# A change to a kernel

A Trainium2 kernel in Tile. Each change is traced through the code before it is run; then its result is given, and at the end why.

## The inputs

From the reference program:

~~~python
D_MODEL = 1024
BATCH = 1
SEQ = 256
DEPTH = 2
N_MIXERS = 2
N_HEADS = 8
HEAD_DIM = D_MODEL // N_HEADS
ATTN_WIDTH = N_HEADS * HEAD_DIM
BLOCK = 256
TOPK_BLOCKS = 3
QUERY_CHUNK = 32
CONV_WIDTH = 3
D_FF = int(math.ceil((8 * D_MODEL / 3) / 256) * 256)
N_ATTN_LAYERS = (DEPTH + 1) // 2
N_CONV_LAYERS = DEPTH // 2
EPS = 1e-6
kernel_name = "hybrid_moba_shortconv_adaln"
_drawn_inputs = setup_inputs
def setup_inputs(seed: int = 0) -> dict:
    key = jax.random.key(seed)
    ks = jax.random.split(key, 16)
    f32 = jnp.float32
    nrm = lambda k, shape, s: (jax.random.normal(k, shape, f32) * s)
    return {
        "x": nrm(ks[0], (BATCH, SEQ, D_MODEL), 1.0),
        "c": nrm(ks[1], (BATCH, D_MODEL), 1.0),
        "w_ada": nrm(ks[2], (DEPTH, D_MODEL, 6 * D_MODEL), 0.5 * D_MODEL ** -0.5),
        "b_ada": nrm(ks[3], (DEPTH, 6 * D_MODEL), 0.02),
        "norm_mix": 1.0 + nrm(ks[4], (DEPTH, D_MODEL), 0.02),
        "norm_ffn": 1.0 + nrm(ks[5], (DEPTH, D_MODEL), 0.02),
        "w_qkv": nrm(ks[6], (N_ATTN_LAYERS, D_MODEL, 3 * ATTN_WIDTH), D_MODEL ** -0.5),
        "w_o": nrm(ks[7], (N_ATTN_LAYERS, ATTN_WIDTH, D_MODEL), ATTN_WIDTH ** -0.5),
        "q_gain": 1.0 + nrm(ks[8], (N_ATTN_LAYERS, HEAD_DIM), 0.02),
        "k_gain": 1.0 + nrm(ks[9], (N_ATTN_LAYERS, HEAD_DIM), 0.02),
        "w_in": nrm(ks[10], (N_CONV_LAYERS, D_MODEL, 3 * D_MODEL), D_MODEL ** -0.5),
        "conv_w": nrm(ks[11], (N_CONV_LAYERS, CONV_WIDTH, D_MODEL), CONV_WIDTH ** -0.5),
        "w_out": nrm(ks[12], (N_CONV_LAYERS, D_MODEL, D_MODEL), D_MODEL ** -0.5),
        "w_gate_up": nrm(ks[13], (DEPTH, D_MODEL, 2 * D_FF), D_MODEL ** -0.5),
        "w_down": nrm(ks[14], (DEPTH, D_FF, D_MODEL), D_FF ** -0.5),
    }
def setup_inputs(seed=0):
    import zlib
    import numpy as np
    out = dict(_drawn_inputs(seed))
    spreads = {}
    factors = {'norm_mix': 4.619, 'norm_ffn': 6.491, 'q_gain': 8.0, 'k_gain': 8.0}
    for name, (base, spread) in spreads.items():
        noise = np.random.default_rng([zlib.crc32(name.encode()), seed]).standard_normal(out[name].shape)
        drawn = base * np.exp(spread * noise) if base else spread * noise
        out[name] = __import__('jax').numpy.asarray(drawn.astype(out[name].dtype))
    for name, factor in factors.items():
        out[name] = (out[name] * factor).astype(out[name].dtype)
    return out
~~~

## The kernel

This version passes the check below.

~~~python
from contextlib import ExitStack
import concourse.bass as bass
import concourse.tile as tile
from concourse import mybir
from concourse._compat import with_exitstack
from concourse.masks import make_identity
F32 = mybir.dt.float32
F32R = mybir.dt.float32r
AF = mybir.ActivationFunctionType
ALU = mybir.AluOpType
AX = mybir.AxisListType
P = 128
S = 256
D = 1024
KD = D // P
H = 8
HD = 128
DEPTH = 2
D_FF = 2816
KF = D_FF // P
CW = 256
EPS = 1e-6
MASKED = -1e30
SH_M, SC_M, G_M, SH_F, SC_F, G_F = range(6)
@with_exitstack
def trunk_kernel(ctx: ExitStack, tc: tile.TileContext, x, c, w_ada, b_ada, norm_mix, norm_ffn, w_qkv, w_o,
                 q_gain, k_gain, w_in, conv_w, w_out, w_gate_up, w_down, out):
    nc = tc.nc
    const = ctx.enter_context(tc.tile_pool(name="const", bufs=1))
    wpool = ctx.enter_context(tc.tile_pool(name="wpool", bufs=1))
    act = ctx.enter_context(tc.tile_pool(name="act", bufs=1))
    tmp = ctx.enter_context(tc.tile_pool(name="tmp", bufs=2))
    psum = ctx.enter_context(tc.tile_pool(name="psum", bufs=1, space=bass.MemoryType.PSUM))
    def ps_gemm(name):
        return psum.tile([P, 2, CW], F32, tag="gemm", name=name, bufs=4)
    def ps_misc(name):
        return psum.tile([P, 512], F32, tag="misc", name=name, bufs=2)
    def ps_alt(name):
        return psum.tile([P, 512], F32, tag="alt", name=name, bufs=2)
    crow = const.tile([KD, P], F32, name="crow")
    nc.sync.dma_start(crow, c[0].rearrange("(j p) -> j p", p=P))
    ident = const.tile([P, P], F32, name="ident")
    make_identity(nc, ident)
    one = const.tile([P, 1], F32, name="one")
    nc.vector.memset(one, 1.0)
    inv_d = const.tile([P, 1], F32, name="inv_d")
    nc.vector.memset(inv_d, 1.0 / D)
    eps = const.tile([P, 1], F32, name="eps")
    nc.vector.memset(eps, EPS)
    causal = const.tile([P, P], F32, name="causal")
    nc.gpsimd.memset(causal, 0.0)
    nc.gpsimd.affine_select(out=causal, in_=causal, pattern=[[-1, P]], compare_op=ALU.is_ge, fill=MASKED, base=0,
                            channel_multiplier=1)
    mask_r = const.tile([P, P], F32R, name="mask_r")
    ident_r = const.tile([P, P], F32R, name="ident_r")
    def columns(rows, n, name):
        dst = const.tile([P, n], F32, name=name)
        ps = ps_misc(name + "_ps")
        nc.tensor.transpose(ps[:, :n], rows[:n], ident[:n, :n])
        nc.vector.tensor_copy(dst, ps[:, :n])
        return dst
    c_ps = ps_misc("c_ps")
    nc.tensor.transpose(c_ps[:, :KD], crow, ident[:KD, :KD])
    sc = const.tile([P, KD], F32, name="sc")
    nc.scalar.activation(sc, c_ps[:, :KD], AF.Silu)
    def load(src, nk, ncol, name):
        wf = wpool.tile([P, 8, CW], F32, tag="wf", name=name, bufs=5)
        flat = wf.rearrange("p k c -> p (k c)")[:, :nk * ncol].rearrange("p (k c) -> p k c", c=ncol)
        nc.sync.dma_start(flat, src.rearrange("(k p) c -> p k c", p=P))
        return flat
    def prep(src, nk, name):
        wf = load(src, nk, CW, "wf_" + name)
        wh = wpool.tile([P, 8, CW], F32R, tag="wh", name="wh_" + name, bufs=3)
        wl = wpool.tile([P, 8, CW], F32R, tag="wl", name="wl_" + name, bufs=3)
        split_w(wf, wh, wl, nk)
        return wh, wl
    def split_w(wf, wh, wl, nk):
        half = nk // 2
        for a, b in ((0, half), (half, nk)):
            nc.scalar.activation(wh[:, a:b], wf[:, a:b], AF.Copy)
            nc.vector.tensor_sub(wl[:, a:b], wf[:, a:b], wh[:, a:b].bitcast(F32))
    mod = const.tile([P, DEPTH * 48], F32, name="mod")
    acc_of = {}
    def ada_piece(l, part, i):
        w = load(w_ada[l, i * 256:(i + 1) * 256, part * D:(part + 1) * D], 2, D, f"wa_{l}_{part}_{i}")
        if i == 0:
            acc_of[l, part] = tmp.tile([P, D], F32, tag="acc", name=f"acc_{l}_{part}")
        acc = acc_of[l, part]
        for kk in range(2):
            k = 2 * i + kk
            if k == 0:
                nc.vector.tensor_scalar(acc, w[:, kk], sc[:, k:k + 1], None, op0=ALU.mult)
            else:
                nc.vector.scalar_tensor_tensor(acc, w[:, kk], sc[:, k:k + 1], acc, op0=ALU.mult, op1=ALU.add)
        if i == 3:
            ps = ps_misc(f"mod_ps_{l}_{part}")
            for j in range(KD):
                nc.tensor.matmul(ps[:, j:j + 1], acc[:, j * P:(j + 1) * P], one, start=True, stop=True)
            col = l * 48 + part * KD
            nc.vector.tensor_add(mod[:, col:col + KD], ps[:, :KD], b_cols[:, col:col + KD])
            if part in (SC_M, SC_F):
                g = v_cols[:, (0 if part == SC_M else 16) + l * KD:][:, :KD]
                nc.vector.scalar_tensor_tensor(mod[:, col:col + KD], mod[:, col:col + KD], 1.0, g,
                                               op0=ALU.add, op1=ALU.mult)
    def mcol(l, part, k):
        i = l * 48 + part * KD + k
        return mod[:, i:i + 1]
    def ada_block(part, b):
        return load(w_ada[0, :, part * D + b * CW:][:, :CW], KD, CW, f"wa0_{part}_{b}")
    first = ada_block(SC_M, 0)
    brow = const.tile([DEPTH * 48, P], F32, name="brow")
    nc.sync.dma_start(brow, b_ada.rearrange("l (j p) -> (l j) p", p=P))
    vrow = const.tile([58, P], F32, name="vrow")
    nc.sync.dma_start(vrow[0:16], norm_mix.rearrange("l (j p) -> (l j) p", p=P))
    nc.sync.dma_start(vrow[16:32], norm_ffn.rearrange("l (j p) -> (l j) p", p=P))
    nc.sync.dma_start(vrow[32:56], conv_w[0].rearrange("w (j p) -> (w j) p", p=P))
    nc.sync.dma_start(vrow[56:57], q_gain)
    nc.sync.dma_start(vrow[57:58], k_gain)
    x_tok = act.tile([P, 2, D], F32, tag="zh", name="x_tok")
    nc.sync.dma_start(x_tok, x[0].rearrange("(t p) d -> p t d", p=P))
    nc.vector.tensor_copy(mask_r, causal)
    nc.vector.tensor_copy(ident_r, ident)
    b_cols = columns(brow, DEPTH * 48, "b_cols")
    v_cols = columns(vrow, 58, "v_cols")
    qg = const.tile([P, 1], F32, name="qg")
    nc.vector.tensor_scalar(qg, v_cols[:, 56:57], HD ** -0.5, None, op0=ALU.mult)
    kg = v_cols[:, 57:58]
    def conv_col(j, k):
        return v_cols[:, 32 + j * KD + k:][:, :1]
    chunks = []
    def add(key, src, nk=KD):
        chunks.append(("w", key, src, nk))
    def ada(l, part):
        return [("a", l, part, i) for i in range(4)]
    def mix(adas, ws):
        done = 0
        for i, w in enumerate(ws):
            chunks.append(w)
            want = (len(adas) * (i + 1)) // len(ws)
            chunks.extend(adas[done:want])
            done = want
    def w(key, src, nk=KD):
        return ("w", key, src, nk)
    qkv = []
    for n, t in ((1, "k"), (2, "v")):
        for j in range(4):
            qkv.append(w((t, j), w_qkv[0][:, n * D + j * CW:][:, :CW]))
    mix(ada(0, G_M) + ada(0, SH_F) + ada(0, SC_F), qkv + [w(("o", j), w_o[0][:, j * CW:][:, :CW]) for j in range(4)])
    def ffn_chunks(l):
        gu, dn = [], []
        for j in range(KF // 2):
            gu.append(w(("g", l, j), w_gate_up[l][:, j * CW:][:, :CW]))
            gu.append(w(("u", l, j), w_gate_up[l][:, D_FF + j * CW:][:, :CW]))
        for j in range(4):
            for i, (a, n) in enumerate(((0, 8), (8, 8), (16, 6))):
                dn.append(w(("d", l, j, i), w_down[l][a * P:(a + n) * P, j * CW:(j + 1) * CW], n))
        return gu, dn
    gu, dn = ffn_chunks(0)
    mix(ada(0, G_F) + ada(1, SH_M) + ada(1, SC_M), gu)
    mix(ada(1, G_M), dn)
    cin = []
    for j in range(4):
        for n, t in ((1, "cg"), (2, "cu"), (0, "cb")):
            cin.append(w((t, j), w_in[0][:, n * D + j * CW:][:, :CW]))
    mix(ada(1, SH_F) + ada(1, SC_F), cin + [w(("co", j), w_out[0][:, j * CW:][:, :CW]) for j in range(4)])
    gu, dn = ffn_chunks(1)
    mix(ada(1, G_F), gu)
    mix([], dn)
    ready = {}
    pos = [0]
    order = [i for i, ch in enumerate(chunks) if ch[0] == "w"]
    place = {chunks[i][1]: n for n, i in enumerate(order)}
    AHEAD = 2
    def produce(upto):
        while pos[0] < len(chunks) and pos[0] <= upto:
            ch = chunks[pos[0]]
            if ch[0] == "a":
                ada_piece(*ch[1:])
            else:
                ready[ch[1]] = prep(ch[2], ch[3], "_".join(map(str, ch[1])))
            pos[0] += 1
    def get(key):
        n = place[key]
        produce(order[min(n + AHEAD, len(order) - 1)])
        return ready.pop(key)
    def mm3(ps, lhs, rhs, first, last):
        (ah, al), (bh, bl) = lhs, rhs
        nc.tensor.matmul(ps, ah, bh, start=first, stop=False, skip_group_check=True)
        nc.tensor.matmul(ps, ah, bl, start=False, stop=False, skip_group_check=True)
        nc.tensor.matmul(ps, al, bh, start=False, stop=last, skip_group_check=True)
    def feat_gemm(parts, xs, nk):
        xh, xl = xs
        for k in range(nk):
            for ps, (wh, wl) in parts:
                for o in range(2):
                    cs = slice(o * P, (o + 1) * P)
                    mm3(ps[:, o], (wh[:, k, cs], wl[:, k, cs]), (xh[:, k], xl[:, k]),
                        k == 0 and o == 0, k == nk - 1)
    def tok_gemm(parts, xs, nk):
        xh, xl = xs
        for k in range(nk):
            for ps, (wh, wl) in parts:
                for t in range(2):
                    ts = slice(t * P, (t + 1) * P)
                    mm3(ps[:, t], (xh[:, k, ts], xl[:, k, ts]), (wh[:, k], wl[:, k]),
                        k == 0 and t == 0, k == nk - 1)
    def new_pair(tag, name, nk):
        return (act.tile([P, nk, S], F32R, tag=tag + "h", name=name + "h"),
                act.tile([P, nk, S], F32R, tag=tag + "l", name=name + "l"))
    xT = act.tile([P, KD, S], F32, name="xT")
    def rstd_rows(r, name):
        ps = ps_misc(name)
        for t in range(2):
            nc.tensor.transpose(ps[:, t * P:(t + 1) * P], r[:, t:t + 1].to_broadcast([P, P]), ident)
        return ps[:, :S]
    def modulated_tile(hs, l, sh, scl, rows, k, name):
        t = tmp.tile([P, S], F32, tag="t", name="t_" + name, bufs=3)
        nc.vector.scalar_tensor_tensor(t, xT[:, k], mcol(l, scl, k), rows, op0=ALU.mult, op1=ALU.mult)
        nc.scalar.activation(hs[0][:, k], t, AF.Identity, bias=mcol(l, sh, k))
        nc.vector.scalar_tensor_tensor(hs[1][:, k], t, mcol(l, sh, k), hs[0][:, k].bitcast(F32),
                                       op0=ALU.add, op1=ALU.subtract)
    def modulated(l, sh, scl, rows, name):
        hs = new_pair("h", name, KD)
        for k in range(KD):
            modulated_tile(hs, l, sh, scl, rows, k, f"{name}_{k}")
        return hs
    class Norm:
        def __init__(self, name):
            self.name, self.n = name, 0
        def take(self, k):
            sq = tmp.tile([P, S], F32, tag="sq", name=f"sq_{self.name}_{k}", bufs=3)
            nc.scalar.activation(sq, xT[:, k], AF.Square)
            if self.n == 0:
                self.sum = sq
            elif self.n < KD - 1:
                s = tmp.tile([P, S], F32, tag="ssum", name=f"ss_{self.name}_{k}")
                nc.gpsimd.tensor_tensor(s, self.sum, sq, op=ALU.add)
                self.sum = s
            else:
                self.last = sq
            self.n += 1
        def rows(self):
            ps = ps_misc("ms_" + self.name)
            for t in range(2):
                ts = slice(t * P, (t + 1) * P)
                nc.tensor.matmul(ps[:, t:t + 1], self.sum[:, ts], inv_d, start=True, stop=False)
                nc.tensor.matmul(ps[:, t:t + 1], self.last[:, ts], inv_d, start=False, stop=True)
            sd = tmp.tile([P, 2], F32, tag="sd", name="sd_" + self.name)
            nc.scalar.activation(sd, ps[:, :2], AF.Sqrt, bias=eps)
            r = tmp.tile([P, 2], F32, tag="rs", name="rs_" + self.name)
            nc.vector.reciprocal(r, sd)
            return rstd_rows(r, "rr_" + self.name)
    def residual(ps, l, gate, k):
        nc.vector.scalar_tensor_tensor(xT[:, k], ps, mcol(l, gate, k), xT[:, k], op0=ALU.mult, op1=ALU.add)
    def out_proj(keys, xs, l, gate, done):
        for j, ks in enumerate(keys):
            pss = [psum.tile([P, S], F32, tag="gemm", name=f"op_{ks[0][0]}_{l}_{j}_{o}", bufs=4) for o in range(2)]
            base = 0
            total = sum(nk for _, nk in ks)
            for key, nk in ks:
                wh, wl = get(key)
                for o in range(2):
                    cs = slice(o * P, (o + 1) * P)
                    for k in range(nk):
                        mm3(pss[o], (wh[:, k, cs], wl[:, k, cs]), (xs[0][:, base + k], xs[1][:, base + k]),
                            base + k == 0, base + k == total - 1)
                base += nk
            for o in range(2):
                residual(pss[o], l, gate, 2 * j + o)
                done(2 * j + o)
    def split(dst, k, src, name, psum_src=False):
        nc.scalar.activation(dst[0][:, k], src, AF.Copy)
        nc.vector.tensor_sub(dst[1][:, k], src, dst[0][:, k].bitcast(F32))
    def ffn(l, rows, done):
        hs = modulated(l, SH_F, SC_F, rows, f"f{l}")
        av = new_pair("a", f"a{l}", KF)
        for j in range(KF // 2):
            pg, pu = ps_gemm(f"pg_{l}_{j}"), ps_gemm(f"pu_{l}_{j}")
            if j == 0:
                feat_gemm([(pg, get(("g", l, j))), (pu, get(("u", l, j)))], hs, KD)
            else:
                feat_gemm([(pg, get(("g", l, j)))], hs, KD)
                feat_gemm([(pu, get(("u", l, j)))], hs, KD)
            s = tmp.tile([P, 2, S], F32, tag="s", name=f"s_{l}_{j}")
            nc.scalar.activation(s, pg, AF.Silu)
            a = tmp.tile([P, 2, S], F32, tag="a", name=f"a_{l}_{j}")
            nc.vector.tensor_mul(a, s, pu)
            split(av, slice(2 * j, 2 * j + 2), a, f"{l}_{j}")
        out_proj([[(("d", l, j, i), n) for i, n in enumerate((8, 8, 6))] for j in range(4)], av, l, G_F, done)
    def mod_block(ps, part, b):
        col = part * KD + 2 * b
        m = mod[:, col:col + 2]
        nc.vector.tensor_add(m, ps, b_cols[:, col:col + 2])
        if part == SC_M:
            nc.vector.scalar_tensor_tensor(m, m, 1.0, v_cols[:, 2 * b:2 * b + 2], op0=ALU.add, op1=ALU.mult)
    def on_vector(part, b, w):
        acc = tmp.tile([P, 2, P], F32, tag="t", name=f"acc_{part}_{b}", bufs=3)
        for k in range(KD):
            for o in range(2):
                wo = w[:, k, o * P:(o + 1) * P]
                if k == 0:
                    nc.vector.tensor_scalar(acc[:, o], wo, sc[:, k:k + 1], None, op0=ALU.mult)
                else:
                    nc.vector.scalar_tensor_tensor(acc[:, o], wo, sc[:, k:k + 1], acc[:, o], op0=ALU.mult, op1=ALU.add)
        ps = ps_misc(f"mod_ps_{part}_{b}")
        for o in range(2):
            nc.tensor.matmul(ps[:, o:o + 1], acc[:, o], one, start=True, stop=True)
        mod_block(ps[:, :2], part, b)
    def on_tensor(part, b, w):
        ps = ps_alt(f"mod_ps_{part}_{b}")
        for k in range(KD):
            nc.tensor.matmul(ps[:, :CW], sc[:, k:k + 1].to_broadcast([P, P]), w[:, k], start=k == 0, stop=k == KD - 1)
        cols = tmp.tile([P, 2], F32, tag="mx", name=f"cols_{part}_{b}")
        for o in range(2):
            diag = tmp.tile([P, P], F32, tag="sqh", name=f"diag_{part}_{b}_{o}")
            nc.vector.scalar_tensor_tensor(diag, ps[:, o * P:(o + 1) * P], 1.0, ident, op0=ALU.mult, op1=ALU.mult,
                                           accum_out=cols[:, o:o + 1])
        mod_block(cols, part, b)
    def x_features(b):
        ps = ps_alt(f"xT_ps_{b}")
        for kk in range(2):
            for t in range(2):
                nc.tensor.transpose(ps[:, kk * S + t * P:][:, :P], x_tok[:, t, (2 * b + kk) * P:][:, :P], ident)
        nc.scalar.activation(xT[:, 2 * b:2 * b + 2], ps.rearrange("p (k s) -> p k s", s=S), AF.Copy)
    hs = new_pair("h", "m0", KD)
    pqs = [ps_gemm(f"pq_{j}") for j in range(4)]
    on_tensor(SC_M, 0, first)
    ssq = const.tile([P, 2], F32, name="ssq0")
    for t in range(2):
        sq = tmp.tile([P, D], F32, tag="acc", name=f"sq0_{t}")
        nc.scalar.activation(sq, x_tok[:, t], AF.Square, accum_out=ssq[:, t:t + 1])
    std = const.tile([P, 2], F32, name="std0")
    nc.scalar.activation(std, ssq, AF.Sqrt, bias=eps, scale=1.0 / D)
    rstd0 = const.tile([P, 2], F32, name="rstd0")
    nc.vector.reciprocal(rstd0, std)
    x_features(0)
    rows0 = rstd_rows(rstd0, "rr_0")
    on_tensor(SH_M, 0, ada_block(SH_M, 0))
    for b in range(4):
        wf = load(w_qkv[0][b * CW:(b + 1) * CW, 0:D], 2, D, f"wf_q_{b}")
        wh = wpool.tile([P, 8, CW], F32R, tag="wh", name=f"wh_q_{b}", bufs=3)
        wl = wpool.tile([P, 8, CW], F32R, tag="wl", name=f"wl_q_{b}", bufs=3)
        for kk in range(2):
            modulated_tile(hs, 0, SH_M, SC_M, rows0, 2 * b + kk, f"m0_{2 * b + kk}")
        split_w(wf.rearrange("p k (j c) -> p (k j) c", c=CW), wh, wl, 8)
        for kk in range(2):
            k = 2 * b + kk
            for j in range(4):
                for t in range(2):
                    ts = slice(t * P, (t + 1) * P)
                    mm3(pqs[j][:, t], (hs[0][:, k, ts], hs[1][:, k, ts]), (wh[:, 4 * kk + j], wl[:, 4 * kk + j]),
                        k == 0 and t == 0, k == KD - 1)
            if kk == 0 and b < 3:
                x_features(b + 1)
                on_vector(SC_M, b + 1, ada_block(SC_M, b + 1))
                on_tensor(SH_M, b + 1, ada_block(SH_M, b + 1))
    qT = act.tile([P, 2, H, S], F32, tag="ah", name="qkT")
    vp = act.tile([P, 2 * D + H * 3 * P], F32, tag="al", name="vp")
    v_sb = vp[:, :2 * D].rearrange("p (t d) -> p t d", d=D)
    probs = vp[:, 2 * D:].rearrange("p (h s) -> p h s", s=3 * P)
    rq = const.tile([P, 4, 2, 2], F32, name="rq")
    def tok_rstd(dst, src, name):
        ss = tmp.tile([P, 4], F32, tag="ss", name="ss_" + name)
        for t in range(2):
            for h in range(2):
                sq = tmp.tile([P, HD], F32, tag="sqh", name=f"sqh_{name}_{t}{h}")
                nc.scalar.activation(sq, src[:, t, h * HD:(h + 1) * HD], AF.Square,
                                     accum_out=ss[:, 2 * t + h:2 * t + h + 1])
        sd = tmp.tile([P, 4], F32, tag="sd4", name="sd_" + name)
        nc.scalar.activation(sd, ss, AF.Sqrt, bias=eps, scale=1.0 / HD)
        nc.vector.reciprocal(dst, sd)
    def to_features(n, j, src):
        name = f"{n}_{j}"
        tk = tmp.tile([P, 2, CW], F32, tag="s", name="tk_" + name)
        if n == 0:
            tok_rstd(rq[:, j].rearrange("p t h -> p (t h)"), src, name)
            nc.scalar.activation(tk, src, AF.Copy)
        else:
            rk = tmp.tile([P, 4], F32, tag="rk", name="rk_" + name)
            tok_rstd(rk, src, name)
            for t in range(2):
                for h in range(2):
                    cs = slice(h * HD, (h + 1) * HD)
                    nc.vector.tensor_scalar(tk[:, t, cs], src[:, t, cs], rk[:, 2 * t + h:2 * t + h + 1], None,
                                            op0=ALU.mult)
        pt = ps_misc("pt_" + name)
        for h in range(2):
            for t in range(2):
                nc.tensor.transpose(pt[:, h * S + t * P:][:, :P], tk[:, t, h * HD:(h + 1) * HD], ident)
        nc.scalar.activation(qT[:, n, 2 * j:2 * j + 2], pt.rearrange("p (h s) -> p h s", s=S), AF.Copy,
                             scale=kg if n else qg)
    def softmax(h):
        q, k = qT[:, 0, h], qT[:, 1, h]
        ps = ps_alt(f"s_{h}")
        nc.tensor.matmul(ps[:, 0:P], q[:, 0:P], k[:, 0:P], start=True, stop=False, skip_group_check=True)
        nc.tensor.matmul(ps[:, P:3 * P], q[:, P:S], k, start=False, stop=False, skip_group_check=True)
        nc.tensor.matmul(ps[:, 0:P], ident_r, mask_r, start=False, stop=True, skip_group_check=True)
        nc.tensor.matmul(ps[:, 2 * P:3 * P], ident_r, mask_r, start=False, stop=True, skip_group_check=True)
        mx = tmp.tile([P, 2], F32, tag="mx", name=f"mx_{h}")
        nb = tmp.tile([P, 2], F32, tag="nb", name=f"nb_{h}")
        sums = tmp.tile([P, 2], F32, tag="sums", name=f"sums_{h}")
        rs = tmp.tile([P, 2], F32, tag="rsm", name=f"rsm_{h}")
        pr = tmp.tile([P, 3 * P], F32, tag="a", name=f"pr_{h}")
        spans = (slice(0, P), slice(P, 3 * P))
        for t, sp in enumerate(spans):
            nc.vector.reduce_max(mx[:, t:t + 1], ps[:, sp], axis=AX.X)
        r = rq[:, h // 2, :, h % 2]
        nc.vector.scalar_tensor_tensor(nb, mx, -1.0, r, op0=ALU.mult, op1=ALU.mult)
        for t, sp in enumerate(spans):
            nc.scalar.activation(pr[:, sp], ps[:, sp], AF.Exp, bias=nb[:, t:t + 1], scale=r[:, t:t + 1],
                                 accum_out=sums[:, t:t + 1])
        nc.vector.reciprocal(rs, sums)
        for t, sp in enumerate(spans):
            nc.vector.tensor_scalar(pr[:, sp], pr[:, sp], rs[:, t:t + 1], None, op0=ALU.mult)
        pt = ps_misc(f"prt_{h}")
        for i in range(3):
            nc.tensor.transpose(pt[:, i * P:(i + 1) * P], pr[:, i * P:(i + 1) * P], ident)
        nc.scalar.activation(probs[:, h], pt[:, :3 * P], AF.Copy)
    for j in range(4):
        to_features(0, j, pqs[j])
    for j in range(4):
        pk = ps_gemm(f"pk_{j}")
        tok_gemm([(pk, get(("k", j)))], hs, KD)
        to_features(1, j, pk)
        for h in (2 * j, 2 * j + 1):
            softmax(h)
    ov = new_pair("z", "ov", H)
    for j in range(4):
        pv = ps_gemm(f"pv_{j}")
        tok_gemm([(pv, get(("v", j)))], hs, KD)
        nc.scalar.activation(v_sb[:, :, j * CW:(j + 1) * CW], pv, AF.Copy)
        for h in (2 * j, 2 * j + 1):
            po = ps_misc(f"po_{h}")
            cs = slice(h * HD, (h + 1) * HD)
            nc.tensor.matmul(po[:, :S], v_sb[:, 0, cs], probs[:, h, :S], start=True, stop=False)
            nc.tensor.matmul(po[:, P:S], v_sb[:, 1, cs], probs[:, h, S:], start=False, stop=True)
            split(ov, h, po[:, :S], f"o{h}")
    n0 = Norm("n0")
    out_proj([[(("o", j), KD)] for j in range(4)], ov, 0, G_M, n0.take)
    n1 = Norm("n1")
    ffn(0, n0.rows(), n1.take)
    hs = modulated(1, SH_M, SC_M, n1.rows(), "m1")
    zv = new_pair("z", "zv", KD)
    ups = [act.tile([P, 2, S + 2], F32, tag=f"up{i}", name=f"up{i}") for i in range(2)]
    for u in ups:
        nc.vector.memset(u[:, :, 0:2], 0.0)
    for j in range(4):
        pc, pu, pb = ps_gemm(f"pc_{j}"), ps_gemm(f"pu_{j}"), ps_gemm(f"pb_{j}")
        wc, wu = get(("cg", j)), get(("cu", j))
        feat_gemm([(pc, wc), (pu, wu)], hs, KD)
        cg = tmp.tile([P, 2, S], F32, tag="s", name=f"cg_{j}")
        nc.scalar.activation(cg, pc, AF.Copy)
        up = ups[j % 2]
        nc.vector.tensor_mul(up[:, :, 2:], cg, pu)
        feat_gemm([(pb, get(("cb", j)))], hs, KD)
        y = tmp.tile([P, 2, S], F32, tag="a", name=f"y_{j}")
        for o in range(2):
            k = 2 * j + o
            nc.scalar.activation(y[:, o], up[:, o, 0:S], AF.Copy, scale=conv_col(0, k))
            for i in (1, 2):
                nc.vector.scalar_tensor_tensor(y[:, o], up[:, o, i:i + S], conv_col(i, k), y[:, o],
                                               op0=ALU.mult, op1=ALU.add)
        z = tmp.tile([P, 2, S], F32, tag="s", name=f"z_{j}")
        nc.vector.tensor_mul(z, y, pb)
        split(zv, slice(2 * j, 2 * j + 2), z, f"z{j}")
    n2 = Norm("n2")
    out_proj([[(("co", j), KD)] for j in range(4)], zv, 1, G_M, n2.take)
    of = out[0].rearrange("(t p) d -> p t d", p=P)
    o_sb = {}
    def store(k):
        ps = ps_misc(f"out_ps_{k}")
        for t in range(2):
            nc.tensor.transpose(ps[:, t * P:(t + 1) * P], xT[:, k, t * P:(t + 1) * P], ident)
        j, o = divmod(k, 2)
        if o == 0:
            o_sb[j] = tmp.tile([P, 2, 2 * P], F32, tag="s", name=f"osb_{j}")
        nc.scalar.activation(o_sb[j][:, :, o * P:(o + 1) * P], ps[:, :S].rearrange("p (t f) -> p t f", t=2), AF.Copy)
        if j == 3:
            nc.sync.dma_start(of[:, :, k * P:(k + 1) * P], o_sb[j][:, :, o * P:(o + 1) * P])
        elif o == 1:
            nc.sync.dma_start(of[:, :, j * 2 * P:(j + 1) * 2 * P], o_sb[j])
    ffn(1, n2.rows(), store)
_INS = ["x", "c", "w_ada", "b_ada", "norm_mix", "norm_ffn", "w_qkv", "w_o", "q_gain", "k_gain", "w_in", "conv_w",
        "w_out", "w_gate_up", "w_down"]
_OUTS = [((1, S, D), "float32")]
def kernel(**inputs):
    import numpy as _np
    import concourse.bacc as _bacc
    import concourse.tile as _tile
    from concourse import mybir as _mybir
    from concourse.bass_utils import run_bass_kernel_spmd as _run
    nc = _bacc.Bacc("TRN2", target_bir_lowering=False, num_devices=1)
    arrays, args = {}, []
    for name in _INS:
        a = _np.ascontiguousarray(inputs[name])
        arrays[f"in_{name}_dram"] = a
        args.append(nc.dram_tensor(f"in_{name}_dram", a.shape, _mybir.dt.from_np(a.dtype), kind="ExternalInput").ap())
    for i, (shape, dtype) in enumerate(_OUTS):
        dt = _mybir.dt.from_np(_np.dtype(dtype))
        args.append(nc.dram_tensor(f"out_{i}_dram", shape, dt, kind="ExternalOutput").ap())
    with _tile.TileContext(nc) as tc:
        trunk_kernel(tc, *args)
    r = _run(nc, [arrays], core_ids=[0])
    return r.results[0]["out_0_dram"]
~~~

## The check

Each version is built for the chip and then run in the instruction-level simulator with its race detector on. The run must end, and the outputs must be finite and agree with the reference within bounds. A version can fail by a data race, a semaphore race, a deadlock, NaN or inf, wrong values, a read of memory that it has not written, or a refusal by the build. The simulator fills memory that was never written with NaN and refuses most reads of bytes that still belong to an earlier tile. Tile gives a tile its slot at its first write; tiles of one tag take their slots in the order in which the code first writes them, while other ready work may be reordered; a deadlock over slots is found when the kernel is built. The race detector takes semaphore waits and drains, with what follows from them, as order. Queue order serves between TensorE's matmuls and transposes, except in the row-tile case below; on another engine it does not order a compute instruction's write after an earlier compute instruction's read, whatever the distance. It also counts as data races, when nothing orders them, two engines on one PSUM bank and 32-partition quadrant, reads included; two matmuls from different row tiles of one tiling mode into one bank and quadrant; and two Pool instructions in which different Q7 cores both read or both write the same 16 partitions, the cores being counted from each operand's start partition. A wait on an engine's compute instruction covers its earlier compute instructions. Most reads of SBUF or PSUM bytes last written under another tensor's name are refused, padding included.

## Change 1, to the kernel above

~~~diff
--- before.py
+++ after.py
@@ -35,6 +35,8 @@
         return psum.tile([P, 2, CW], F32, tag="gemm", name=name, bufs=4)
     def ps_misc(name):
         return psum.tile([P, 512], F32, tag="misc", name=name, bufs=2)
+    def ps_alt2(name):
+        return psum.tile([P, 2, CW], F32, tag="alt", name=name, bufs=2)
     def ps_alt(name):
         return psum.tile([P, 512], F32, tag="alt", name=name, bufs=2)
     crow = const.tile([KD, P], F32, name="crow")
@@ -116,7 +118,8 @@
     nc.sync.dma_start(vrow[32:56], conv_w[0].rearrange("w (j p) -> (w j) p", p=P))
     nc.sync.dma_start(vrow[56:57], q_gain)
     nc.sync.dma_start(vrow[57:58], k_gain)
-    x_tok = act.tile([P, 2, D], F32, tag="zh", name="x_tok")
+    x_flat = act.tile([P, KD * (S + 2)], F32, tag="zh", name="x_tok")
+    x_tok = x_flat[:, :2 * D].rearrange("p (t d) -> p t d", d=D)
     nc.sync.dma_start(x_tok, x[0].rearrange("(t p) d -> p t d", p=P))
     nc.vector.tensor_copy(mask_r, causal)
     nc.vector.tensor_copy(ident_r, ident)
@@ -207,6 +210,14 @@
     def new_pair(tag, name, nk):
         return (act.tile([P, nk, S], F32R, tag=tag + "h", name=name + "h"),
                 act.tile([P, nk, S], F32R, tag=tag + "l", name=name + "l"))
+    RAW = KD * (S + 2)
+    def wide_pair(name):
+        flat = [act.tile([P, RAW], F32R, tag="z" + p, name=name + p) for p in "hl"]
+        return (tuple(f[:, :KD * S].rearrange("p (k s) -> p k s", s=S) for f in flat),
+                tuple(f.rearrange("p (k s) -> p k s", s=S + 2) for f in flat))
+    def raw_in(pair):
+        flat = [t.rearrange("p k s -> p (k s)") for t in pair]
+        return tuple(f[:, KF * S - RAW:].rearrange("p (k s) -> p k s", s=S + 2) for f in flat)
     xT = act.tile([P, KD, S], F32, name="xT")
     def rstd_rows(r, name):
         ps = ps_misc(name)
@@ -225,8 +236,8 @@
             modulated_tile(hs, l, sh, scl, rows, k, f"{name}_{k}")
         return hs
     class Norm:
-        def __init__(self, name):
-            self.name, self.n = name, 0
+        def __init__(self, name, l, sh, scl, raw):
+            self.name, self.n, self.l, self.sh, self.scl, self.raw = name, 0, l, sh, scl, raw
         def take(self, k):
             sq = tmp.tile([P, S], F32, tag="sq", name=f"sq_{self.name}_{k}", bufs=3)
             nc.scalar.activation(sq, xT[:, k], AF.Square)
@@ -239,6 +250,16 @@
             else:
                 self.last = sq
             self.n += 1
+            rh, rl = self.raw
+            a = mcol(self.l, self.scl, k)
+            nc.scalar.activation(rh[:, k, :S], xT[:, k], AF.Copy, scale=a)
+            nc.vector.scalar_tensor_tensor(rl[:, k, :S], xT[:, k], a, rh[:, k, :S].bitcast(F32), op0=ALU.mult,
+                                           op1=ALU.subtract)
+            if k == 0:
+                i = self.l * 48 + self.sh * KD
+                sh = mod[:, i:i + KD].unsqueeze(2).to_broadcast([P, KD, 2])
+                nc.scalar.activation(rh[:, :, S:], sh, AF.Copy)
+                nc.vector.tensor_sub(rl[:, :, S:], sh, rh[:, :, S:].bitcast(F32))
         def rows(self):
             ps = ps_misc("ms_" + self.name)
             for t in range(2):
@@ -249,7 +270,9 @@
             nc.scalar.activation(sd, ps[:, :2], AF.Sqrt, bias=eps)
             r = tmp.tile([P, 2], F32, tag="rs", name="rs_" + self.name)
             nc.vector.reciprocal(r, sd)
-            return rstd_rows(r, "rr_" + self.name)
+            rows = tmp.tile([P, S], F32, tag="rrow", name="rrow_" + self.name, bufs=1)
+            nc.scalar.activation(rows, rstd_rows(r, "rr_" + self.name), AF.Copy)
+            return rows
     def residual(ps, l, gate, k):
         nc.vector.scalar_tensor_tensor(xT[:, k], ps, mcol(l, gate, k), xT[:, k], op0=ALU.mult, op1=ALU.add)
     def out_proj(keys, xs, l, gate, done):
@@ -271,20 +294,43 @@
     def split(dst, k, src, name, psum_src=False):
         nc.scalar.activation(dst[0][:, k], src, AF.Copy)
         nc.vector.tensor_sub(dst[1][:, k], src, dst[0][:, k].bitcast(F32))
-    def ffn(l, rows, done):
+    def raw_gemm(keys, raw, rows, name):
+        pss = [[psum.tile([P, S + 2], F32, tag="gemm", name=f"raw_{name}_{i}{o}", bufs=4) for o in range(2)]
+               for i in range(2)]
+        ws = [get(k) for k in keys]
+        for k in range(KD):
+            for ps, (wh, wl) in zip(pss, ws):
+                for o in range(2):
+                    cs = slice(o * P, (o + 1) * P)
+                    mm3(ps[o], (wh[:, k, cs], wl[:, k, cs]), (raw[0][:, k], raw[1][:, k]), k == 0, k == KD - 1)
+        res = []
+        for i, tag in enumerate("sa"):
+            y = tmp.tile([P, 2, S], F32, tag=tag, name=f"rawy_{name}_{i}")
+            b = tmp.tile([P, 2], F32, tag="rawb", name=f"rawb_{name}_{i}")
+            for o in range(2):
+                nc.vector.tensor_copy(b[:, o:o + 1], pss[i][o][:, S:S + 1])
+                nc.vector.tensor_mul(y[:, o], pss[i][o][:, :S], rows)
+            res.append((y, b))
+        return res
+    def ffn(l, norm, av, done):
+        rows = norm.rows()
         hs = modulated(l, SH_F, SC_F, rows, f"f{l}")
-        av = new_pair("a", f"a{l}", KF)
         for j in range(KF // 2):
-            pg, pu = ps_gemm(f"pg_{l}_{j}"), ps_gemm(f"pu_{l}_{j}")
             if j == 0:
-                feat_gemm([(pg, get(("g", l, j))), (pu, get(("u", l, j)))], hs, KD)
+                (s, bs), (a, ba) = raw_gemm([("g", l, j), ("u", l, j)], norm.raw, rows, f"f{l}")
+                for o in range(2):
+                    nc.scalar.activation(s[:, o], s[:, o], AF.Silu, bias=bs[:, o:o + 1])
+                    nc.vector.scalar_tensor_tensor(a[:, o], a[:, o], ba[:, o:o + 1], s[:, o], op0=ALU.add,
+                                                   op1=ALU.mult)
             else:
+                new = ps_alt2 if j == 1 else ps_gemm
+                pg, pu = new(f"pg_{l}_{j}"), new(f"pu_{l}_{j}")
                 feat_gemm([(pg, get(("g", l, j)))], hs, KD)
                 feat_gemm([(pu, get(("u", l, j)))], hs, KD)
-            s = tmp.tile([P, 2, S], F32, tag="s", name=f"s_{l}_{j}")
-            nc.scalar.activation(s, pg, AF.Silu)
-            a = tmp.tile([P, 2, S], F32, tag="a", name=f"a_{l}_{j}")
-            nc.vector.tensor_mul(a, s, pu)
+                s = tmp.tile([P, 2, S], F32, tag="s", name=f"s_{l}_{j}")
+                nc.scalar.activation(s, pg, AF.Silu)
+                a = tmp.tile([P, 2, S], F32, tag="a", name=f"a_{l}_{j}")
+                nc.vector.tensor_mul(a, s, pu)
             split(av, slice(2 * j, 2 * j + 2), a, f"{l}_{j}")
         out_proj([[(("d", l, j, i), n) for i, n in enumerate((8, 8, 6))] for j in range(4)], av, l, G_F, done)
     def mod_block(ps, part, b):
@@ -424,7 +470,7 @@
         to_features(1, j, pk)
         for h in (2 * j, 2 * j + 1):
             softmax(h)
-    ov = new_pair("z", "ov", H)
+    ov, _ = wide_pair("ov")
     for j in range(4):
         pv = ps_gemm(f"pv_{j}")
         tok_gemm([(pv, get(("v", j)))], hs, KD)
@@ -435,23 +481,33 @@
             nc.tensor.matmul(po[:, :S], v_sb[:, 0, cs], probs[:, h, :S], start=True, stop=False)
             nc.tensor.matmul(po[:, P:S], v_sb[:, 1, cs], probs[:, h, S:], start=False, stop=True)
             split(ov, h, po[:, :S], f"o{h}")
-    n0 = Norm("n0")
+    av = new_pair("a", "a0", KF)
+    n0 = Norm("n0", 0, SH_F, SC_F, raw_in(av))
     out_proj([[(("o", j), KD)] for j in range(4)], ov, 0, G_M, n0.take)
-    n1 = Norm("n1")
-    ffn(0, n0.rows(), n1.take)
-    hs = modulated(1, SH_M, SC_M, n1.rows(), "m1")
-    zv = new_pair("z", "zv", KD)
+    zv, zraw = wide_pair("zv")
+    n1 = Norm("n1", 1, SH_M, SC_M, zraw)
+    ffn(0, n0, av, n1.take)
+    rows = n1.rows()
+    hs = modulated(1, SH_M, SC_M, rows, "m1")
     ups = [act.tile([P, 2, S + 2], F32, tag=f"up{i}", name=f"up{i}") for i in range(2)]
     for u in ups:
         nc.vector.memset(u[:, :, 0:2], 0.0)
     for j in range(4):
-        pc, pu, pb = ps_gemm(f"pc_{j}"), ps_gemm(f"pu_{j}"), ps_gemm(f"pb_{j}")
-        wc, wu = get(("cg", j)), get(("cu", j))
-        feat_gemm([(pc, wc), (pu, wu)], hs, KD)
-        cg = tmp.tile([P, 2, S], F32, tag="s", name=f"cg_{j}")
-        nc.scalar.activation(cg, pc, AF.Copy)
         up = ups[j % 2]
-        nc.vector.tensor_mul(up[:, :, 2:], cg, pu)
+        if j == 0:
+            (cg, bc), (cu, bu) = raw_gemm([("cg", j), ("cu", j)], zraw, rows, "m1")
+            for o in range(2):
+                nc.scalar.activation(cg[:, o], cg[:, o], AF.Identity, bias=bc[:, o:o + 1])
+                nc.vector.scalar_tensor_tensor(up[:, o, 2:], cu[:, o], bu[:, o:o + 1], cg[:, o], op0=ALU.add,
+                                               op1=ALU.mult)
+        else:
+            pc, pu = ps_gemm(f"pc_{j}"), ps_gemm(f"pu_{j}")
+            feat_gemm([(pc, get(("cg", j)))], hs, KD)
+            feat_gemm([(pu, get(("cu", j)))], hs, KD)
+            cg = tmp.tile([P, 2, S], F32, tag="s", name=f"cg_{j}")
+            nc.scalar.activation(cg, pc, AF.Copy)
+            nc.vector.tensor_mul(up[:, :, 2:], cg, pu)
+        pb = ps_alt2(f"pb_{j}")
         feat_gemm([(pb, get(("cb", j)))], hs, KD)
         y = tmp.tile([P, 2, S], F32, tag="a", name=f"y_{j}")
         for o in range(2):
@@ -463,7 +519,8 @@
         z = tmp.tile([P, 2, S], F32, tag="s", name=f"z_{j}")
         nc.vector.tensor_mul(z, y, pb)
         split(zv, slice(2 * j, 2 * j + 2), z, f"z{j}")
-    n2 = Norm("n2")
+    av = new_pair("a", "a1", KF)
+    n2 = Norm("n2", 1, SH_F, SC_F, raw_in(av))
     out_proj([[(("co", j), KD)] for j in range(4)], zv, 1, G_M, n2.take)
     of = out[0].rearrange("(t p) d -> p t d", p=P)
     o_sb = {}
@@ -479,7 +536,7 @@
             nc.sync.dma_start(of[:, :, k * P:(k + 1) * P], o_sb[j][:, :, o * P:(o + 1) * P])
         elif o == 1:
             nc.sync.dma_start(of[:, :, j * 2 * P:(j + 1) * 2 * P], o_sb[j])
-    ffn(1, n2.rows(), store)
+    ffn(1, n2, av, store)
 _INS = ["x", "c", "w_ada", "b_ada", "norm_mix", "norm_ffn", "w_qkv", "w_o", "q_gain", "k_gain", "w_in", "conv_w",
         "w_out", "w_gate_up", "w_down"]
 _OUTS = [((1, S, D), "float32")]
~~~

### Trace

1. Hunks in order.
 - `ps_alt2`: tag "alt", [P,2,256] F32, one 2 KiB bank, 2 slots.
 - `x_flat`: tag "zh", [P,2064] F32; `x_tok` is a view of its first 2048 columns.
 - `wide_pair`: tags zh/zl, [P,2064] F32R, seen as [8,256] and as [8,258]. `raw_in`: the last 2064 columns of the 5632-column "ah"/"al" pair.
 - `Norm.__init__`/`take`: `take` now writes `rh`, `rl` from `xT[:, k]`, `mcol(l, scl, k)` and, at k=0, the shift columns of `mod`.
 - `rows`: result copied to a new SBUF tag "rrow", 1 slot.
 - `raw_gemm`: four "gemm" tiles [P,258], tags "s", "a", new "rawb".
 - `ffn`: takes the Norm and `av`; j=0 uses `raw_gemm`, j=1 uses `ps_alt2`.
 - Main body: `ov`, `zv` from `wide_pair`; `av` made before the Norms; the conv loop takes `raw_gemm` at j=0 and `ps_alt2` for `pb`.

2. SBUF space, bytes per partition.
 - wpool: 40960 + 24576 + 24576 = 90112.
 - act: zh and zl 8256 each, hh and hl 8192 each, ah and al 22528 each, xT 8192, up0/up1 2080 each after padding: 90304.
 - tmp: acc 8192, t 3072, sq 3072, ssum 2048, s 4096, a 4096, sqh 1024, nine small tags 576, rrow 1024, rawb 64: 27264.
 - const: seven 512-byte tiles 3584; mod 384, b_cols 384, v_cols 256, rq 64, eight small tiles 256: 4928.
 - Total 212608. The Trainium skill's SBUF page gives about 208 KiB usable, 212992. It fits, narrowly.

3. PSUM: gemm 4, misc 2, alt 2, still eight banks. A [P,258] F32 output is 1032 bytes, inside one bank. Each raw group has its own tile, so a start at k=0 clears no other group's bits.

4. Do the raw views overlap live data? In `raw_in` the offset is 5632 - 2064 = 3568, which lies in k-tile 13. `split(av, ...)` reaches k-tiles 12 and 13 at j=6, while raw is read only at j=0. In `wide_pair`, `split(zv, ...)` at j=0 writes columns 0..511 of the tile whose raw view was read by `raw_gemm` earlier in the code. Both are overlaps within one tile, and Tile tracks write-after-read on its access history. They close.

5. Tag turnover. "ah" held `qT`, "al" held `vp`; their last readers (`softmax`, the `po` matmuls) are written before `out_proj` for "o", where a0 is first written. "zh" held `x_tok`, then `ov`; `zv` is first written by `n1.take(0)`, after the "o" projection finished with `ov`. The order of first writes agrees with the code.

6. Are the new shift columns legal operands? `rh[:, :, S:]` is a [P,8,2] output with partitions in dim 0; the source repeats each column with step 0. `rl` and `rh` are F32R tiles written by ScalarE and VectorE. `take(0)` writes all eight pairs, and `raw_gemm` runs after all eight `take`s, so `raw[0][:, k]`, 258 wide, is fully written. The algebra holds too: r·(W·(x·a)) + W·sh, with the shift carried in column S.

7. The weight ring at j=0 of `ffn`: `get(("g",0,0))`, then `get(("u",0,0))`, reaches a fourth `wh` with 3 slots. That fourth first write waits for the "g" pair to be released. The matmuls need only the first two pairs, written earlier, so the wait ends. No cycle appears.

8. Who writes `mcol(l, scl, k)` before `take` reads it? Formerly SC_F was read in `modulated`, after the whole projection; now `take(0)` reads it inside `out_proj`.
 - `mix(ada(0, G_M) + ada(0, SH_F) + ada(0, SC_F), qkv + o)` has 12 pieces and 12 weights, so `want` = i+1. The list is w0, a0, w1, a1, ..., w11, a11.
 - Pieces a0..a3 are G_M, a4..a7 SH_F, a8..a11 SC_F. The weights are k0..k3 at 0..3, v at 4..7, o at 8..11.
 - `ada_piece` writes `mod` only under `if i == 3:`, so SC_F is written only in a11, at list position 23.

9. Trip j=0 of `out_proj`: `get(("o",0))` has n=8 and calls `produce(order[10])`, position 20. Executed so far: w0..w10 and a0..a9. Then `residual`, `done(0)`, so `n0.take(0)` runs `a = mcol(self.l, self.scl, k)` with l=0, scl=4: column 32. Pieces a10 and a11 have not been emitted.
 - Trip j=1: n=9, `order[11]` is position 22, so a10 is emitted and a11 is not. `take(2)` and `take(3)` read columns 34 and 35.
 - Trip j=2: n=10, `order[12]` is position 24, the first "g" weight. a11 is emitted at last, so `take(4)` onward is sound.

10. Could something else have filled columns 32..35? `mod_block` is used only for SC_M and SH_M: columns 8..15 and 0..7. G_M went to 16..23 and SH_F (by a7) to 24..31. `mod` is a const tile with no memset. Columns 32..39 have no writer until a11.
 - Could Tile move a11 ahead of the read? It takes dependences from program order: the read comes first, so the later write is held behind it. On every schedule the read finds unwritten bytes.
 - The residual's G_M columns and the shift columns read at k=0 are written by a3 and a7, so those reads are sound.

11. The other Norms. n1 needs (1,SH_M) and (1,SC_M), mixed into the "gu" chunks ahead of all "d" weights; sound. n2 needs (1,SC_F): 8 pieces over 16 weights, `want` = 8(i+1)//16. `get(("co",0))` is weight 12 of that list and produces to weight 14, with seven pieces emitted; the eighth, which writes SC_F, follows weight 15. The same fault would recur there.

12. Ranking. Space, banks, tags and overlaps close. The certain fault is that `n0.take(0)` reads `mod[:, 32:33]` as the `scale` of an ACTIVATE and as a VectorE scalar before any instruction writes it. It is ordered, hence no race. The bytes hold the simulator's NaN fill, which would spread into `rh`, `rl` and the first FFN block if not stopped at the read. The forecast is a failure as a read of never-written memory, with NaN as the other face of the same fault.

Verdict before the run: it reads memory that it has not written, or goes out of bounds (chance of passing: 3 in 100).

### Result

The version read memory that it had not written, or went out of bounds.

~~~text
RuntimeError: Attempt to read data for sbuf tensor mod_94 (id: 15) accessed memory that's uninitialized
~~~

## Trying a fix

Steps 8 to 10 found it: the uninitialized `mod_94` is `mod`, likely column 32 in `n0.take(0)`. Step 11's `n2` slip is the same. Every piece must precede its output projection, so both `mix` calls spread pieces only over the weights before it.

~~~diff
--- before.py
+++ after.py
@@ -149,5 +149,6 @@
         for j in range(4):
             qkv.append(w((t, j), w_qkv[0][:, n * D + j * CW:][:, :CW]))
-    mix(ada(0, G_M) + ada(0, SH_F) + ada(0, SC_F), qkv + [w(("o", j), w_o[0][:, j * CW:][:, :CW]) for j in range(4)])
+    mix(ada(0, G_M) + ada(0, SH_F) + ada(0, SC_F), qkv)
+    mix([], [w(("o", j), w_o[0][:, j * CW:][:, :CW]) for j in range(4)])
     def ffn_chunks(l):
         gu, dn = [], []
@@ -166,5 +167,6 @@
         for n, t in ((1, "cg"), (2, "cu"), (0, "cb")):
             cin.append(w((t, j), w_in[0][:, n * D + j * CW:][:, :CW]))
-    mix(ada(1, SH_F) + ada(1, SC_F), cin + [w(("co", j), w_out[0][:, j * CW:][:, :CW]) for j in range(4)])
+    mix(ada(1, SH_F) + ada(1, SC_F), cin)
+    mix([], [w(("co", j), w_out[0][:, j * CW:][:, :CW]) for j in range(4)])
     gu, dn = ffn_chunks(1)
     mix(ada(1, G_F), gu)
~~~

Twelve pieces over eight weights end after the last v weight; eight over twelve end after the last cb weight. Both lists are therefore emitted before the first `take` that needs them. Weight order, tile sizes and tags stay the same, so space is unchanged. Denser pieces put more loads into the five `wf` slots, but each waits only on earlier work. The remaining risk is a fault in the raw products that the stopped run never reached. Chance of passing: 88 in 100.

The patched version passed the check.

The pass bears out that the two `mix` calls together leave no such read for `n0` or `n2`; neither hunk was run alone, and the patched version was not run on a chip. The patch gives up spreading these pieces over the "o" and "co" weights. The cause's "must precede its output projection" is too strong: pieces emitted by `get(("o", 0))`, up to weight 10, would also serve.

## Why change 1 failed

A value has to be written, in program order, before it is read, since Tile keeps that order and does not move a later write ahead of the read. The message reports the read of unwritten bytes; the order of emission comes from the code. Before the change, `modulated` read the scale columns only after the whole projection had driven production past them. A chip would be harmed: by the code, it would scale by leftover SBUF bytes.

The trace in hindsight. The forecast of failure was right. Steps 8 to 10 decided it, and the recount agrees with them, as it does with step 2's space sum. The result settles step 12's doubt between a refused read and spreading NaN: the read was refused. Step 11's second fault, in `n2`, is right by count, but the failing run stopped earlier, so it was not seen to fail. The patched version lacks it, because all eight pieces of that list are emitted before the "co" weights.

To carry over. When a change moves the read of a computed column into a loop that itself drives production of that column, count which pieces have been emitted before each read, from the first trip on, look-ahead included, for every layer's list.
